# A change to a kernel

A Trainium2 kernel in raw Bass. Each change is traced through the code before it is run; then its result is given, and at the end why.

## The inputs

From the reference program:

~~~python
D_MODEL = 1024
BATCH = 1
SEQ = 512
DEPTH = 1
CTX_LEN = 256
GRID_W = 64
RET_HEADS = 8
RET_DK = 64
RET_DV = 64
QK_WIDTH = RET_HEADS * RET_DK
RET_WIDTH = RET_HEADS * RET_DV
RET_CHUNK = 128
ROPE_PAIRS_PER_AXIS = RET_DK // 4
ROPE_BASE = 10000.0
FNET_GROUPS = 4
FNET_GROUP_DIM = 128
FNET_WIDTH = FNET_GROUPS * FNET_GROUP_DIM
MIX_WIDTH = RET_WIDTH + FNET_WIDTH
Q_OFF = 0
K_OFF = Q_OFF + QK_WIDTH
V_OFF = K_OFF + QK_WIDTH
G_OFF = V_OFF + RET_WIDTH
F_OFF = G_OFF + RET_WIDTH
IN_WIDTH = F_OFF + FNET_WIDTH
PEER_HEADS = 8
PEER_D_KEY = 256
PEER_N_KEYS = 128
PEER_N_EXPERTS = PEER_N_KEYS * PEER_N_KEYS
PEER_TOPK = 16
PEER_BLOCK = 128
N_MOD = 6
EPS = 1e-6
kernel_name = 'hybrid_retention_fnet_peer_dit_layer'
_drawn_inputs = setup_inputs
def setup_inputs(seed: int = 0) -> dict:
    key = jax.random.key(seed)
    ks = jax.random.split(key, 24)
    f32 = jnp.float32
    def nrm(k, shape, scale):
        return jax.random.normal(k, shape, f32) * scale
    def gain(k, shape):
        return 1.0 + 0.05 * jax.random.normal(k, shape, f32)
    base_decay = -(5.0 + jnp.arange(RET_HEADS, dtype=f32)) * np.float32(np.log(2.0))
    return {
        'x': nrm(ks[0], (BATCH, SEQ, D_MODEL), 1.0),
        'c': nrm(ks[1], (BATCH, D_MODEL), 1.0),
        'ctx': nrm(ks[2], (BATCH, CTX_LEN, D_MODEL), 1.0),
        'c_ctx': nrm(ks[3], (D_MODEL,), 1.0),
        'w_ada': nrm(ks[4], (DEPTH, D_MODEL, N_MOD * D_MODEL), 0.5 * D_MODEL ** -0.5),
        'b_ada': nrm(ks[5], (DEPTH, N_MOD * D_MODEL), 0.01),
        'norm_pre_mix': gain(ks[6], (DEPTH, D_MODEL)),
        'norm_post_mix': gain(ks[7], (DEPTH, D_MODEL)),
        'w_in': nrm(ks[8], (DEPTH, D_MODEL, IN_WIDTH), D_MODEL ** -0.5),
        'ret_decay_fwd': base_decay[None, :] + nrm(ks[9], (DEPTH, RET_HEADS), 0.05),
        'ret_decay_bwd': base_decay[None, :] + nrm(ks[10], (DEPTH, RET_HEADS), 0.05),
        'ret_norm_gain': gain(ks[11], (DEPTH, RET_WIDTH)),
        'w_out': nrm(ks[12], (DEPTH, MIX_WIDTH, D_MODEL), MIX_WIDTH ** -0.5),
        'norm_pre_ffn': gain(ks[13], (DEPTH, D_MODEL)),
        'norm_post_ffn': gain(ks[14], (DEPTH, D_MODEL)),
        'peer_w_query': nrm(ks[15], (DEPTH, D_MODEL, PEER_HEADS * PEER_D_KEY), D_MODEL ** -0.5),
        'peer_sub_keys_1': nrm(ks[16], (DEPTH, PEER_N_KEYS, PEER_D_KEY // 2), (PEER_D_KEY // 2) ** -0.5),
        'peer_sub_keys_2': nrm(ks[17], (DEPTH, PEER_N_KEYS, PEER_D_KEY // 2), (PEER_D_KEY // 2) ** -0.5),
        'peer_u': nrm(ks[18], (DEPTH, PEER_N_EXPERTS, D_MODEL), D_MODEL ** -0.5),
        'peer_v': nrm(ks[19], (DEPTH, PEER_N_EXPERTS, D_MODEL), D_MODEL ** -0.5),
    }
def setup_inputs(seed=0):
    import zlib
    import numpy as np
    out = dict(_drawn_inputs(seed))
    spreads = {}
    factors = {'norm_post_ffn': 3.984}
    for name, (base, spread) in spreads.items():
        noise = np.random.default_rng([zlib.crc32(name.encode()), seed]).standard_normal(out[name].shape)
        drawn = base * np.exp(spread * noise) if base else spread * noise
        out[name] = jnp.asarray(drawn.astype(out[name].dtype))
    for name, factor in factors.items():
        out[name] = (out[name] * factor).astype(out[name].dtype)
    return out
~~~

## The kernel

This version passes the check below. Parts that the changes do not touch are left out, as marked.

~~~python
from contextlib import ExitStack
import math
import numpy as np
import concourse.bass as bass
from concourse import mybir
F32 = mybir.dt.float32
F32R = mybir.dt.float32r
U32 = mybir.dt.uint32
F16 = mybir.dt.float16
ALU = mybir.AluOpType
ACT = mybir.ActivationFunctionType
AX = mybir.AxisListType.X
P = 128
D = 1024
KC = D // P
N = 512
TB = N // P
NCTX = 256
CB = NCTX // P
GRID_W = 64
HEADS = 8
# ... lines 22 to 29 left out
PICKS = PH * TOPK
KEYS = 128
EB = 128
# ... lines 33 to 42 stand in the diff
X_BANKS = (2, 3, 4, 5, 6, 7, 2, 3)
X_EARLY = 6
ACT_COLUMNS = (2, 4, 6)
# ... lines 46 to 67 left out
G_EARLY = 9
# ... lines 69 to 99 left out
def gathers_at():
# ... lines 101 to 103 left out
    first = []
# ... lines 105 to 109 left out
C_C, C_BADA, C_NPM, C_NPF, C_POST, C_RET, C_DECP, C_DECH, C_END = 0, 16, 64, 72, 80, 96, 100, 108, 124
ROPE_KINDS = 6
# ... lines 112 to 117 left out
def plan_units():
    units = []
    for piece in (1, 2, 4, 0, 3):
        units += [("in", piece * W512, j) for j in range(4)]
# ... lines 122 to 128 stand in the diff
    es = ExitStack()
    with es:
        def sem(name):
            return es.enter_context(nc.semaphore(name))
        base = 16896
        K = 1024
        rA = base
        rC = rA + 32 * K
        rH = rC + 16 * K
        rD = rH + 8 * K
        rE = rD + 16 * K
        rJ = rE + 32 * K
        rF = rJ + 16 * K
        rG = rF + 16 * K
        rB = rG + 16 * K
        rI = rB + 16 * K
        rS = rI + 16 * K
        small_at = [rS]
        def at(name, offset, shape, dt=F32):
            return nc.alloc_sbuf_tensor_at(name, [P] + shape, dt, offset=offset)
        def small(name, shape, dt=F32):
            size = 4 * int(np.prod(shape))
            t = at(name, small_at[0], shape, dt)
            small_at[0] += -(-size // 64) * 64
            assert small_at[0] <= 229344
            return t
        hT_hi = at("hT_hi", rA, [KC, N], F32R)
        hT_lo = at("hT_lo", rA + 16 * K, [KC, N], F32R)
        q_dec = at("q_dec", rF, [2, 2, N])
        dec_rows = at("dec_rows", rJ + 12 * K, [PAIRS, 2, P])
        ck_w = [at("ck_w_fwd", rB + 12 * K, [CB, W512]), at("ck_w_bwd", rJ + 8 * K, [CB, W512])]
        k_w = [at("k_w_fwd", rB, [TB - 1, W512]), at("k_w_bwd", rB + 6 * K, [TB - 1, W512])]
        state = [at("state_fwd", rE + 16 * K, [TB, PAIRS, P]), at("state_bwd", rE + 24 * K, [TB, PAIRS, P])]
        xs = at("xs", rC, [TB, D])
        tab_raw = at("tab_raw", rC, [T_END])
# ... lines 164 to 177 stand in the diff
        cxT = at("cxT", rB + 8 * K, [KC, NCTX])
        gate = at("gate", rH, [TB, W512])
        gg_mix = at("gg_mix", rA + 24 * K, [D])
        gg_last = at("gg_last", rH + 4 * K, [D])
        raw = at("raw", rD, [RAW, D])
# ... lines 183 to 185 left out
        rows = [at(f"rows{i}", row_at[i], [D]) for i in range(G_EARLY)]
# ... lines 187 to 195 left out
        cx = at("cx", rJ + 8 * K, [CB, D])
# ... lines 197 to 211 left out
        cT_hi = at("cT_hi", rB, [KC, NCTX], F32R)
        cT_lo = at("cT_lo", rB + 8 * K, [KC, NCTX], F32R)
# ... lines 214 to 236 left out
        grp_g = at("grp_g", rF, [BUFS, GRP, ND])
        grp_w = at("grp_w", rF + 24 * K, [BUFS, CHUNKS, GRP, CHUNK])
        x2_back = at("x2_back", rI, [TB, D])
        fin = at("fin", rA, [TB, D])
        fin_sq = at("fin_sq", rD, [D])
        colp = small("colp", [C_END])
# ... lines 243 to 256 stand in the diff
        lg = small("lg", [24])
        lgt = small("lgt", [6, 24])
        ck_pos = small("ck_pos", [2, CB])
        ck_dec = small("ck_dec", [2, CB, HEADS])
        delta = small("delta", [P])
        r_fwd = small("r_fwd", [P])
# ... lines 263 to 268 left out
        row_start = small("row_start", [TOPK])
        low_bits = small("low_bits", [1], U32)
        cp = small("cp", [PICKS], U32)
        sm = small("sm", [TB * PH])
        ids = small("ids", [PICKS], U32)
        sp_w = small("sp_w", [PICKS])
# ... lines 275 to 304 stand in the diff
        qk_tr, qk_taken = sem("qk_tr"), sem("qk_taken")
        dft1_done, y_r, y_l, dft2_done, four_r, four_l = (
            sem("dft1_done"), sem("y_r"), sem("y_l"), sem("dft2_done"), sem("four_r"), sem("four_l"))
# ... lines 308 to 341 left out
        def unit_src(n):
            kind, c0, j = units[n]
            src = dram_k[kind].rearrange("(c p) n -> p c n", p=P)
# ... lines 345 to 370 left out
        @block.sync
        def _(sp):
            def load_unit(n):
# ... lines 374 to 385 stand in the diff
                    sp.dma_start(x2[:], x.rearrange("(b p) d -> p b d", p=P)).then_inc(x_again, 16)
                if n == RAW:
                    sp.dma_start(rope_sb[:], rope).then_inc(tail_in, 16)
                    sp.dma_start(keys_sb[:], keys).then_inc(tail_in, 16)
                load_unit(n)
            sp.wait_ge(xn_done, 10)
            sp.dma_start(x2_dram.rearrange("(b p) d -> p b d", p=P), x2[:]).then_inc(x2_out, 16)
            def load_u(b):
                if b >= U_RING:
                    sp.wait_ge(u_lo, b - U_RING + 1)
# ... lines 396 to 443 left out
        def _(pool):
# ... lines 445 to 465 left out
            pool.memset(row_start[:, 0:1], 0.0).then_inc(iotas, 1)
            for i0, i1, at0, width in ((1, 4, 16, 8), (4, 8, 40, 4), (8, 16, 56, 1)):
# ... lines 468 to 475 stand in the diff
                pool.dma_start(part_w[u % PART_RING][:], w_ada[kc * P:(kc + 1) * P, (2 + g) * D:(3 + g) * D],
                               ).then_inc(part_in[u % PART_RING], 16)
# ... lines 478 to 480 left out
            def rest(b):
                pool.wait_ge(u_hi, b + 1)
                pool.tensor_tensor(ws_lo[b % 2][:], blk_raw[b % U_RING][:], ws_hi[b % 2][:].bitcast(F32),
                                   ALU.subtract).then_inc(u_lo, 1)
# ... lines 485 to 503 left out
        def _(act):
            act.dma_start(colp[:], cols).then_inc(cols_in, 16)
            act.dma_start(ident[:], ident_in).then_inc(ident_ld, 16)
            act.wait_ge(cols_in, 16)
# ... lines 508 to 560 stand in the diff
                    act.wait_ge(*unit_used(s - 2))
                elif s >= SPLIT:
                    act.wait_ge(*unit_used(s - SPLIT))
                act.activation(ws_hi[slot(s)][:], raw[:, n % RAW, :], ACT.Copy).then_inc(split_hi, 1)
            def take_piece(p):
# ... lines 566 to 568 left out
                for tb in (2, 3, 0, 1) if p == 2 else range(TB):
                    src = ps[:, x_banks[p][tb], :]
                    dst = [k_sb[:, tb, :], v_sb[:, tb, :], (low if tb < 2 else up_hi)[:, tb % 2, :], q_sb[:, tb, :]][p]
                    act.activation(dst, src, ACT.Copy).then_inc(proj_taken, 1)
                for cb in range(CB if p < 2 else 0):
# ... lines 574 to 597 stand in the diff
                    act.activation(lgt[:, 0, :], colp[:, C_DECP:C_END], ACT.Exp).then_inc(lg_act, 1)
                if p == 1:
# ... lines 600 to 602 left out
                    act.activation(tab_hi[:], tab_raw[:], ACT.Copy).then_inc(dft_r, 1)
                if p == 3:
# ... lines 605 to 609 left out
                    act.wait_ge(part_done, parts)
# ... lines 611 to 625 left out
            def round_y(g):
                for t in range(2):
# ... lines 628 to 630 left out
                    act.activation(y_hi[:, g % 2, t, 0:FT], ps[:, 2 * g + t, 0:FT], ACT.Copy).then_inc(y_r, 1)
            def round_four(g):
                act.wait_ge(dft2_done, g + 1)
                act.activation(four_hi[:, g, 0:HALF], ps[:, 2 * g, 0:HALF], ACT.Copy)
                act.activation(four_hi[:, g, HALF:N], ps[:, 2 * g, N - 1:HALF - 1:-1], ACT.Copy).then_inc(four_r, 1)
# ... lines 636 to 638 left out
            round_y(2)
            round_four(1)
# ... lines 641 to 647 stand in the diff
                act.activation(ret_sq[:, c2 % 2, :], ps[:, 2 * c2 + 1, :], ACT.Square).then_inc(rsq_done, 1)
            def root_ret(c2):
                act.wait_ge(rms_done, c2 + 1)
                act.activation(ret_rs[:, c2, :], ret_rs[:, c2, :], ACT.Sqrt).then_inc(rrt_done, 1)
            def round_ret(c2):
                act.wait_ge(mixr_done, c2 + 1)
                act.activation(ret_hi[:, c2, :], mix_r[:, c2, :], ACT.Copy).then_inc(ret_r, 1)
            def take_gain(i):
                act.wait_ge(gg_sum, i + 1)
                act.activation((gg_last if i // 2 else gg_mix)[:, i % 2 * 512:i % 2 * 512 + 512], ps[:, GAIN_BANKS[i], :],
# ... lines 658 to 672 stand in the diff
            round_ret(0)
            round_ret(1)
            round_unit(23)
# ... lines 676 to 680 left out
            def square_y(tb, h):
# ... lines 682 to 684 left out
                act.activation(junk2[:, 0, 0:512], ps[:, 2 * tb + h, :], ACT.Square,
                               accum_out=ss[:, 2 * tb + h:2 * tb + h + 1]).then_inc(ysq_done, 1)
# ... lines 687 to 689 left out
            def square_x(tb):
                for h in range(2):
# ... lines 692 to 694 left out
                    act.activation(junk2[:, 1, 0:512], x2[:, tb, h * 512:h * 512 + 512], ACT.Square,
                                   accum_out=ss[:, 8 + 2 * tb + h:9 + 2 * tb + h]).then_inc(xsq_done, 1)
            def root_x(tb):
                act.wait_ge(xms_done, tb + 1)
                act.activation(rs[:, 4 + tb:5 + tb], rs[:, 4 + tb:5 + tb], ACT.Sqrt, scale=1.0 / D).then_inc(xrt_done, 1)
            for tb in range(TB):
# ... lines 701 to 703 left out
                if tb >= 2:
                    round_unit(26 + tb)
                square_x(tb)
                root_x(tb)
            take_gain(2)
            take_gain(3)
# ... lines 710 to 716 stand in the diff
                    last.then_inc(full_hi, 1)
                else:
                    act.wait_ge(full_done, full_count(m))
                    act.activation(hT_hi[:, m, :], full2[:, m, :], ACT.Copy).then_inc(full_hi, 1)
            def take_q(m):
# ... lines 722 to 724 left out
                act.activation(q_t[:, m % 2, :], ps[:, Q_BANKS[m % 2], :], ACT.Copy).then_inc(q_taken, 1)
# ... lines 726 to 756 left out
            def take_w(q):
# ... lines 758 to 761 left out
                for r in range(2):
                    t0 = TOK_STEP * k + 4 * r
                    src = ps[:, 2 + r, :].rearrange("p (t b) -> p b t", t=4)
# ... lines 765 to 800 left out
            for b in range(EB):
# ... lines 802 to 806 left out
                if b % GRP == 0 and b // GRP + BUFS - 1 < GROUPS_V:
                    if b // GRP + BUFS - 1 == GROUPS_V - 1:
                        for half in range(2):
                            act.wait_ge(g_out[half], 16 * (EB // 2))
                    load_group(b // GRP + BUFS - 1)
            act.wait_ge(v_lo, EB)
            for i, tb in enumerate(FIN_ORDER):
                for h in range(2):
# ... lines 815 to 819 left out
                    act.activation(fin_sq[:, 0:512], ps[:, 2 * tb + h, :], ACT.Square,
                                   accum_out=ss[:, 2 * tb + h:2 * tb + h + 1]).then_inc(ysq_done, 1)
                act.wait_ge(yms_done, TB + i + 1)
# ... lines 823 to 840 stand in the diff
                dve.reciprocal(rs[:, first:first + count], rs[:, first:first + count]).then_inc(rs_done, 1)
                dve.wait_ge(rs_done, i + 1)
# ... lines 843 to 908 stand in the diff
                    dve.wait_ge(part_in[u % PART_RING], 16 * (u // PART_RING + 1))
                    if kc == 0:
                        dve.tensor_scalar(part_acc[g][:], part_w[u % PART_RING][:], csil[:, kc, 0:1], None,
                                          ALU.mult).then_inc(part_done, 1)
                    else:
# ... lines 914 to 926 stand in the diff
                    s = tb % 2
                    src = t[:, tb, :].rearrange("p (h a r) -> p h a r", h=HEADS, a=2)
                    one = rope_tmp[:, s, 0, :].rearrange("p (h a r) -> p h a r", h=HEADS, a=2)
                    two = rope_tmp[:, s, 1, :].rearrange("p (h a r) -> p h a r", h=HEADS, a=2)
                    def table(k):
                        return rope_sb[:, tb, kind + k, :].unsqueeze(1).broadcast_to([P, HEADS, 32])
# ... lines 933 to 936 left out
                    for a in range(2):
                        dve.tensor_tensor(one[:, :, a, :], src[:, :, a, :], table(0), ALU.mult).then_inc(rope_step, 1)
                        dve.tensor_tensor(two[:, :, a, :], src[:, :, 1 - a, :], table(1 + a), ALU.mult).then_inc(rope_step, 1)
                    dve.wait_ge(rope_step, rsteps[0] + 4)
                    dve.tensor_tensor(t[:, tb, :], rope_tmp[:, s, 0, :], rope_tmp[:, s, 1, :], ALU.add).then_inc(rope_step, 1)
# ... lines 942 to 1169 left out
            for tb in range(TB):
# ... lines 1171 to 1176 left out
                dve.reciprocal(rs[:, tb:tb + 1], rs[:, tb:tb + 1]).then_inc(yrs_done, 1)
                dve.wait_ge(yrs_done, tb + 1)
                dve.wait_ge(y_scaled, 2 * tb + 2)
                for h in range(2):
                    part = slice(h * 512, h * 512 + 512)
                    dve.scalar_tensor_tensor(x2[:, tb, part], out_tmp[:, tb, part], rs[:, tb:tb + 1], x2[:, tb, part],
                                             ALU.mult, ALU.add).then_inc(x2_done, 1)
                if tb >= 2:
                    rest_unit(26 + tb)
                sum_x(tb)
# ... lines 1187 to 1193 stand in the diff
                    rest_unit(30)
                if m:
                    rest_of(hT_lo[:, m - 1, :], full2[:, m - 1, :], hT_hi[:, m - 1, :], 2 * KC + m - 1)
# ... lines 1197 to 1239 left out
            def search(tb, k, between):
                if tb not in TOP_ORDER[0:2]:
                    best_keys((tb,), (k,), [(h, a) for h in range(PH) for a in range(2)], between)
                first, second = tv[k][:, 0, :, :], tv[k][:, 1, :, :]
# ... lines 1244 to 1385 left out
            for i, tb in enumerate(FIN_ORDER):
# ... lines 1387 to 1393 left out
                dve.scalar_tensor_tensor(rs[:, tb:tb + 1], ss[:, 2 * tb:2 * tb + 1], D * EPS, ss[:, 2 * tb + 1:2 * tb + 2],
                                         ALU.add, ALU.add).then_inc(yms_done, 1)
                gained(1)
                dve.wait_ge(yrt_done, TB + i + 1)
                dve.reciprocal(rs[:, tb:tb + 1], rs[:, tb:tb + 1]).then_inc(yrs_done, 1)
                dve.wait_ge(yrs_done, TB + i + 1)
                dve.wait_ge(y_scaled, 2 * TB + 2 * i + 2)
                for h in range(2):
                    part = slice(h * 512, h * 512 + 512)
                    dve.scalar_tensor_tensor(fin[:, tb, part], fin[:, tb, part], rs[:, tb:tb + 1], x2_back[:, tb, part],
                                             ALU.mult, ALU.add).then_inc(fin_done, 1)
        @block.tensor
        def _(pe):
            def split_mm(o, lh, ll, rh, rl, start, stop):
                pe.matmul(o, lh, rh, start=start, stop=False, skip_group_check=True)
                pe.matmul(o, lh, rl, start=False, stop=False, skip_group_check=True)
                return pe.matmul(o, ll, rh, start=False, stop=stop, skip_group_check=True)
# ... lines 1411 to 1472 stand in the diff
                return hi, lo
            def transpose_pair(m):
                if m >= 4:
                    pe.wait_ge(qk_taken, m - 3)
                for tb in range(TB):
                    src = (k_sb if m < 4 else q_sb)[:, tb, (m % 4) * P:(m % 4 + 1) * P]
                    last = pe.transpose(ps[:, m % 4, tb * P:(tb + 1) * P], src, ident[:])
                last.then_inc(qk_tr, 1)
            def sum_parts(first, last):
                if first == 0:
                    pe.wait_ge(part_done, parts)
# ... lines 1484 to 1518 left out
            for p in range(n_proj):
                for j in range(4):
                    s = 4 * p + j
                    pe.wait_ge(split_lo, s + 1)
                    if p == 4 and j in (1, 2):
                        states(j - 1)
# ... lines 1525 to 1538 stand in the diff
                        if p == 4 and j == 0 and r == 0:
                            pe.wait_ge(mod2_step, 1)
# ... lines 1541 to 1564 left out
            def dft1(g):
                col = slice(g * P, (g + 1) * P)
                for t in range(2):
                    bank = 2 * g + t
# ... lines 1569 to 1614 left out
            def outputs(c2):
                bank = ps[:, 2 * c2 + 1, :]
                pe.wait_ge(qd_done, 2 * c2 + 2)
                pe.wait_ge(st_taken, 4 * TB)
                for d in range(2):
                    for c in range(TB):
                        tok = slice(c * P, (c + 1) * P)
                        pe.matmul(bank[:, tok], state[d][:, c if d == 0 else TB - 1 - c, c2, :],
                                  q_dec[:, c2 % 2, d, tok], start=d == 0 and c == 0, stop=False,
                                  skip_group_check=True)
# ... lines 1625 to 1663 left out
            def out_part(s, tb, start, stop):
                half, j = OUT_UNITS[s - 20]
                hi, lo = unit_k(s)
# ... lines 1667 to 1719 left out
            def query_part(m, kc):
                s = 28 + m
                hi = ws_hi[slot(s)][:].rearrange("p (c n) -> p c n", c=KC)
                lo = ws_lo[slot(s)][:].rearrange("p (c n) -> p c n", c=KC)
# ... lines 1724 to 1752 left out
            def products(b, p, free):
# ... lines 1754 to 1756 left out
                hi = ws_hi[p][:].rearrange("p (c n) -> p c n", c=KC)
                lo = ws_lo[p][:].rearrange("p (c n) -> p c n", c=KC)
# ... lines 1759 to 1828 left out
def tables():
    rows = N // GRID_W
# ... lines 1831 to 1838 left out
    rope = np.ascontiguousarray(kinds.reshape(TB, P, ROPE_KINDS, 32).transpose(1, 0, 2, 3))
# ... lines 1840 to 1846 left out
    small = np.concatenate([np.cos(a), -np.sin(a), np.sin(a)], axis=1) / 256.0
# ... lines 1848 to 1853 left out
    fourier = np.concatenate([big, small, perm[0], perm[1], odd], axis=1)
    return rope, np.ascontiguousarray(fourier.astype(f)), np.eye(P, dtype=f)
def layout(x, c, ctx, c_ctx, w_ada, b_ada, norm_pre_mix, norm_post_mix, w_in, ret_decay_fwd, ret_decay_bwd,
# ... lines 1857 to 1861 left out
    dec = np.stack([np.asarray(ret_decay_fwd)[0], np.asarray(ret_decay_bwd)[0]])
    dec_pairs = np.repeat(dec.reshape(2, PAIRS, 2).transpose(2, 0, 1).reshape(2, 2 * PAIRS), DH, axis=0)
    dec_heads = np.broadcast_to(dec.reshape(1, 2 * HEADS), (P, 2 * HEADS))
    cols = np.concatenate([cc, col(b_ada[0], 6 * KC), col(norm_pre_mix[0], KC), col(norm_pre_ffn[0], KC),
                           col(norm_post_mix[0], KC), col(norm_post_ffn[0], KC), col(ret_norm_gain[0], PAIRS), dec_pairs,
# ... lines 1867 to 1874 stand in the diff
def kernel(**inputs):
    import concourse.bacc as bacc
    from concourse.bass_utils import run_bass_kernel_spmd
    nc = bacc.Bacc("TRN2", target_bir_lowering=False, num_devices=1)
    arrays = {n: np.ascontiguousarray(a) for n, a in layout(**inputs).items()}
# ... lines 1880 to 1887 left out
~~~

## The check

Each version is built for the chip and then run in the instruction-level simulator with its race detector on. The run must end, and the outputs must be finite and agree with the reference within bounds. A version can fail by a data race, a semaphore race, a deadlock, NaN or inf, wrong values, a read of memory that it has not written, or a refusal by the build. The simulator fills memory that was never written with NaN and refuses most reads of bytes that still belong to an earlier tile. The race detector takes semaphore waits and drains, with what follows from them, as order. Queue order serves between TensorE's matmuls and transposes, except in the row-tile case below; on another engine it does not order a compute instruction's write after an earlier compute instruction's read, whatever the distance. It also counts as data races, when nothing orders them, two engines on one PSUM bank and 32-partition quadrant, reads included; two matmuls from different row tiles of one tiling mode into one bank and quadrant; and two Pool instructions in which different Q7 cores both read or both write the same 16 partitions, the cores being counted from each operand's start partition. A wait on an engine's compute instruction covers its earlier compute instructions. Most reads of SBUF or PSUM bytes last written under another tensor's name are refused, padding included.

## Change 1, to the kernel above

~~~diff
--- before.py
+++ after.py
@@ -33,10 +33,7 @@
 NEG = -3.0e38
 RAW = 4
 SPLIT = 4
-ADA_WHOLE = 2
-ADA_HALVES = 2
-WARM = 12
-KEEP = 2
+WARM = 9
 PART_RING = 4
 OUT_UNITS = ((0, 2), (0, 3), (1, 2), (1, 3), (0, 0), (0, 1), (1, 0), (1, 1))
 Q_BANKS = (0, 1)
@@ -122,7 +119,7 @@
     units += [("out", half * W512, j) for half, j in OUT_UNITS]
     units += [("q", c * P, 0) for c in range(2 * PH)]
     return units
-def build(nc, x, ctxt, cols, w_ada, w_in, w_out, w_q, keys, u_t, u_nat, v_nat, rope, fourier, ident_in,
+def build(nc, x, ctxt, cols, ada_mix, w_ada, w_in, w_out, w_q, keys, u_t, u_nat, v_nat, rope, fourier, ident_in,
           out, g_dram, w_dram, x2_dram):
     units = plan_units()
     n_units = len(units)
@@ -164,14 +161,10 @@
         tab_lo = at("tab_lo", rC, [T_END], F32R)
         tab_hi = at("tab_hi", rC + 8 * K, [T_END], F32R)
         x2 = at("x2", rC, [TB, D])
-        ada_w = [at(f"ada_w{k}", rE + 8 * K * k if k < 4 else rF + 8 * K * (k - 4), [2 * D]) for k in range(KC)]
-        ada_hi = [None] * ADA_WHOLE + [at(f"ada_hi{i + ADA_WHOLE}", (rA, rA + 8 * K, rB, rH, rJ, rA)[i], [2 * D], F32R)
-                                       for i in range(KC - ADA_WHOLE)]
-        ada_lo = [None] * ADA_WHOLE + [at(f"ada_lo{k}", rE + 8 * K * k if k < 4 else rF + 8 * K * (k - 4), [2 * D], F32R)
-                                       for k in range(ADA_WHOLE, KC)]
-        mod_rows = at("mod_rows", rI, [2 * D])
-        junk_x = at("junk_x", rA + 16 * K, [D])
-        part_w = [at(f"part_w{i}", (rJ + 8 * K, rJ + 12 * K, rI + 8 * K, rI + 12 * K)[i], [D]) for i in range(PART_RING)]
+        ada_at = (rF, rF + 8 * K, rG, rG + 8 * K, rJ, rI + 8 * K, rI, rH)
+        ada_w = [at(f"ada_w{kc}", ada_at[kc], [KC, 2, P]) for kc in range(KC)]
+        junk_x = at("junk_x", rA + 12 * K, [D])
+        part_w = [at(f"part_w{i}", (rI + 8 * K, rI + 12 * K, rJ + 8 * K, rJ + 12 * K)[i], [D]) for i in range(PART_RING)]
         part_acc = [at(f"part_acc{g}", (rH if g < 2 else rF) + 4 * K * (g % 2), [D]) for g in range(4)]
         diag = [at("diag0", rG + 8 * K, [D]), at("diag1", rB + 8 * K, [D])]
         xT = at("xT", rA + 16 * K, [KC, N])
@@ -243,14 +236,12 @@
         ident = small("ident", [P])
         rope_sb = small("rope_sb", [TB, ROPE_KINDS, 32])
         csil = small("csil", [KC, 4])
-        csil_r = small("csil_r", [KC, 4], F32R)
         ones = small("ones", [P])
         mod2 = small("mod2", [4, KC])
         mod2_a = small("mod2_a", [KC])
         keys_sb = small("keys_sb", [2, KEYS])
         mod_a = small("mod_a", [KC, 2])
         mod_b = small("mod_b", [2 * KC, 2])
-        mod_t = small("mod_t", [2 * KC, 2])
         ss = small("ss", [16])
         rs = small("rs", [8])
         blocks = small("blocks", [P])
@@ -275,30 +266,30 @@
         sp_act = small("sp_act", [PICKS])
         sp_coef = small("sp_coef", [PICKS])
         guard = small("guard", [1])
-        junk = at("junk", rJ + 4 * K, [D])
+        junk = at("junk", rA + 8 * K, [D])
         full2 = at("full2", rI, [KC, N])
         junk2 = at("junk2", rB, [2, D])
         ps = es.enter_context(nc.psum_tensor("ps", [P, 8, 512], F32))
         y_banks = ps[:].rearrange("p (t h) n -> p t (h n)", h=2)
         wide = y_banks[:, TB - 1, :]
+        ada_sums = [ps[:, 5 if kc == 1 else 7, NCTX:NCTX + 4].rearrange("p (s t) -> p s t", s=2) for kc in range(KC)]
         eq = ps[:, 2:6, :].rearrange("p b n -> p (b n)").rearrange("p (h k a) -> p h k a", h=PH, k=TOPK)
-        cols_in, ident_ld, x_in, cx_in = sem("cols_in"), sem("ident_ld"), sem("x_in"), sem("cx_in")
+        cols_in, ident_ld, cx_in = sem("cols_in"), sem("ident_ld"), sem("cx_in")
+        x_in = [sem(f"x_in{tb}") for tb in range(TB)]
         tail_in, dft_in, x_again = sem("tail_in"), sem("dft_in"), sem("x_again")
         ada_in = [sem(f"ada_in{k}") for k in range(KC)]
         part_in = [sem(f"part_in{i}") for i in range(PART_RING)]
         raw_in = [sem(f"raw_in{i}") for i in range(RAW)]
-        ada_r, ada_l = sem("ada_r"), sem("ada_l")
         ada_used, split_hi, split_lo, split_used = (
             sem("ada_used"), sem("split_hi"), sem("split_lo"), sem("split_used"))
         iotas, silu_done, lg_step = sem("iotas"), sem("silu_done"), sem("lg_step")
-        ada_done, rows_out, modc_done, part_done = sem("ada_done"), sem("rows_out"), sem("modc_done"), sem("part_done")
+        part_done = sem("part_done")
         mod2_sum, mod2_step, diag_done, gg_sum = sem("mod2_sum"), sem("mod2_step"), sem("diag_done"), sem("gg_sum")
-        xt_taken, ct_taken = sem("xt_taken"), sem("ct_taken")
         lg_act = sem("lg_act")
         mod_step = sem("mod_step")
         sq_done, ms_done, rt_done, rs_done = sem("sq_done"), sem("ms_done"), sem("rt_done"), sem("rs_done")
         xn_done = sem("xn_done")
-        tr_done, full_done, full_hi, full_lo = sem("tr_done"), sem("full_done"), sem("full_hi"), sem("full_lo")
+        tr_done, ctr_done, full_done, full_hi, full_lo = sem("tr_done"), sem("ctr_done"), sem("full_done"), sem("full_hi"), sem("full_lo")
         proj_taken, f_rest, rope_step = sem("proj_taken"), sem("f_rest"), sem("rope_step")
         turned = sem("turned")
         dft_r, dft_l = sem("dft_r"), sem("dft_l")
@@ -374,12 +365,21 @@
                 if n >= RAW:
                     sp.wait_ge(split_lo, n - RAW + 1)
                 sp.dma_start(unit_dst(n), unit_src(n)).then_inc(raw_in[n % RAW], 16)
-            sp.dma_start(xs[:], x.rearrange("(b p) d -> p b d", p=P)).then_inc(x_in, 16)
+            def load_ada(kc):
+                sp.dma_start(ada_w[kc][:], ada_mix[kc:kc + 1, :, :].rearrange("a p n -> p (a n)")).then_inc(ada_in[kc], 16)
+            for tb in range(TB):
+                sp.dma_start(xs[:, tb, :], x[tb * P:(tb + 1) * P, :]).then_inc(x_in[tb], 16)
+            load_ada(0)
+            load_unit(0)
             sp.dma_start(cx[:], ctxt.rearrange("(b p) d -> p b d", p=P)).then_inc(cx_in, 16)
-            for kc in range(KC):
-                sp.dma_start(ada_w[kc][:], w_ada[kc * P:(kc + 1) * P, 0:2 * D]).then_inc(ada_in[kc], 16)
-            for n in range(n_units):
+            for j in range(1, RAW):
+                load_ada(2 * j - 1)
+                load_ada(2 * j)
+                load_unit(j)
+            load_ada(KC - 1)
+            for n in range(RAW, n_units):
                 if n == 8:
+                    sp.wait_ge(tr_done, KC)
                     sp.dma_start(tab_raw[:], fourier).then_inc(dft_in, 16)
                 if n == 20 + RAW:
                     sp.wait_ge(dft2_done, GROUPS)
@@ -468,8 +468,10 @@
                 pool.iota(row_start[:, i0:i1], [[width, i1 - i0]], base=at0, channel_multiplier=0,
                           allow_small_or_imprecise_dtypes=True).then_inc(iotas, 1)
             pool.iota(low_bits[:], [[0, 1]], base=15, channel_multiplier=0).then_inc(iotas, 1)
-            pool.wait_ge(tr_done, 2 * KC)
+            pool.wait_ge(ada_used, 6)
             for u in range(parts):
+                if u == 2:
+                    pool.wait_ge(ctr_done, KC)
                 if u >= PART_RING:
                     pool.wait_ge(part_done, u - PART_RING + 1)
                 g, kc = divmod(u, KC)
@@ -508,53 +510,23 @@
             act.wait_ge(iotas, 1)
             act.activation(csil[:, :, 0:2], colp[:, C_C:C_BADA].rearrange("p (c t) -> p c t", t=2),
                            ACT.Silu).then_inc(silu_done, 1)
-            act.wait_ge(silu_done, 1)
-            act.activation(csil_r[:, :, 0:2], csil[:, :, 0:2], ACT.Copy).then_inc(silu_done, 1)
-            def squares(srcs, first):
-                for m, (src, bank) in enumerate(srcs):
-                    if first + m:
-                        act.wait_ge(sq_done, first + m)
-                    act.activation(junk[:], src, ACT.Square, accum_out=ss[:, bank:bank + 1]).then_inc(sq_done, 1)
             act.activation(guard[:], csil[:, 0, 2:3], ACT.Sqrt)
-            act.wait_ge(x_in, 16)
-            squares([(xs[:, tb, :], tb) for tb in range(2)], 0)
+            def square(src, bank, done):
+                if done:
+                    act.wait_ge(sq_done, done)
+                act.activation(junk[:], src, ACT.Square, accum_out=ss[:, bank:bank + 1]).then_inc(sq_done, 1)
+            act.wait_ge(x_in[0], 16)
+            square(xs[:, 0, :], 0, 0)
+            act.wait_ge(x_in[2], 16)
+            square(xs[:, 2, :], 2, 1)
             act.wait_ge(ms_done, 3)
             act.activation(rs[:, 0:TB], ss[:, 0:TB], ACT.Sqrt).then_inc(rt_done, 1)
-            act.wait_ge(cx_in, 16)
-            squares([(cx[:, tb, :], TB + tb) for tb in range(CB)], 2)
-            act.wait_ge(ms_done, 4)
-            act.activation(rs[:, TB:TB + CB], ss[:, TB:TB + CB], ACT.Sqrt).then_inc(rt_done, 1)
             def round_full(src, dst, m):
                 act.wait_ge(full_done, m + 1)
                 act.activation(dst, src, ACT.Copy).then_inc(full_hi, 1)
-            def take_x(kc):
-                act.wait_ge(tr_done, 2 * kc + 1)
-                act.activation(xT[:, kc, :], ps[:, 4 + 2 * kc % 4, :], ACT.Copy).then_inc(xt_taken, 1)
-            def round_ada(kc, cols=slice(0, 2 * D)):
-                act.wait_ge(ada_in[kc], 16)
-                if kc == KC - 1:
-                    act.wait_ge(ada_used, ADA_WHOLE + 1)
-                act.activation(ada_hi[kc][:, cols], ada_w[kc][:, cols], ACT.Copy).then_inc(ada_r, 1)
-            take_x(0)
-            take_x(1)
-            round_ada(2)
-            take_x(2)
-            take_x(3)
-            round_ada(3)
-            round_ada(4)
-            take_x(4)
-            take_x(5)
-            round_ada(5)
-            round_ada(6)
-            take_x(6)
-            take_x(7)
-            for half in range(ADA_HALVES):
-                round_ada(KC - 1, slice(half * D, half * D + D))
             def round_unit(n):
                 s = n
                 raw_ready(act, n)
-                if s < SPLIT:
-                    act.wait_ge(ada_used, s + 1)
                 if 20 <= s < 20 + SPLIT:
                     act.wait_ge(ret_done, 2 if s == 20 else PAIRS)
                 elif s in (18, 19):
@@ -574,24 +546,31 @@
                     src = ps[:, c_banks[p][cb], :]
                     act.activation([ck_sb, cv_sb][p][:, cb, :], src, ACT.Copy,
                                    scale=[DH ** -0.5, 1.0][p]).then_inc(proj_taken, 1)
+            def round_column(kc, context):
+                if context:
+                    round_full(cxT[:, kc, :], cT_hi[:, kc, :], 2 * kc + 1)
+                else:
+                    round_full(xT[:, kc, :], hT_hi[:, kc, :], 2 * kc)
             round_unit(0)
-            act.wait_ge(ada_used, KC)
-            act.activation(mod_rows[0:4, 0:D], ps[0:4, 0:2, :].rearrange("p a n -> p (a n)"),
-                           ACT.Copy).then_inc(rows_out, 1)
-            act.wait_ge(ada_done, 1)
-            act.activation(mod_rows[0:4, D:3 * 512], ps[0:4, 2, :], ACT.Copy).then_inc(rows_out, 1)
+            round_column(0, False)
+            act.wait_ge(cx_in, 16)
+            square(cx[:, 0, :], TB, 2)
+            act.wait_ge(ms_done, 5)
+            act.activation(rs[:, TB:TB + CB], ss[:, TB:TB + CB], ACT.Sqrt).then_inc(rt_done, 1)
+            for kc in range(KC):
+                round_column(kc, True)
+                if kc + 1 < KC:
+                    round_column(kc + 1, False)
+                if kc % 2 == 0 and kc < KC - 2:
+                    round_unit(kc // 2 + 1)
             for p in range(n_proj):
                 for j in range(4):
                     if p == n_proj - 1 and j == 2:
                         act.wait_ge(expo_done, HEADS)
                         act.activation(mask[:], mask[:], ACT.Exp).then_inc(mask_done, 1)
                         take_piece(p - 1)
-                    if p or j:
+                    if p:
                         round_unit(4 * p + j)
-                    if p == 0:
-                        for kc in range(2 * j, 2 * j + 2):
-                            round_full(xT[:, kc, :], hT_hi[:, kc, :], 2 * kc)
-                            round_full(cxT[:, kc, :], cT_hi[:, kc, :], 2 * kc + 1)
                 if 0 < p < n_proj - 1:
                     take_piece(p - 1)
                 if p == 0:
@@ -641,7 +620,7 @@
             round_y(3)
             round_four(2)
             round_four(3)
-            def square(c2):
+            def square_ret(c2):
                 act.wait_ge(ret_done, c2 + 1)
                 if c2 >= 2:
                     act.wait_ge(rsum_done, c2 - 1)
@@ -658,15 +637,15 @@
                                ACT.Copy).then_inc(gg_step, 1)
             act.wait_ge(dft1_done, 8)
             take_gain(0)
-            square(0)
+            square_ret(0)
             root_ret(0)
-            square(1)
+            square_ret(1)
             round_unit(20)
             root_ret(1)
-            square(2)
+            square_ret(2)
             take_gain(1)
             root_ret(2)
-            square(3)
+            square_ret(3)
             round_unit(21)
             round_unit(22)
             root_ret(3)
@@ -710,7 +689,7 @@
             round_unit(30)
             for m in range(KC):
                 if m in ACT_COLUMNS:
-                    act.wait_ge(tr_done, 2 * KC + m + 1)
+                    act.wait_ge(tr_done, KC + m + 1)
                     for dst in (full2[:, m, :], hT_hi[:, m, :]):
                         last = act.activation(dst, ps[:, X_BANKS[m], :], ACT.Identity, bias=mod2[:, 1, m:m + 1],
                                               scale=mod2_a[:, m:m + 1])
@@ -823,18 +802,15 @@
                 act.activation(rs[:, tb:tb + 1], rs[:, tb:tb + 1], ACT.Sqrt, scale=1.0 / D).then_inc(yrt_done, 1)
         @block.vector
         def _(dve):
-            dve.wait_ge(silu_done, 2)
-            dve.tensor_tensor(csil_r[:, :, 2:4], csil[:, :, 0:2], csil_r[:, :, 0:2].bitcast(F32),
-                              ALU.subtract).then_inc(silu_done, 1)
-            dve.wait_ge(x_in, 16)
-            for tb in (2, 3):
-                if tb == 3:
-                    dve.wait_ge(ms_done, 1)
-                dve.tensor_tensor_reduce(junk_x[:], xs[:, tb, :], xs[:, tb, :], 1.0, 0.0, ALU.mult, ALU.add,
-                                         ss[:, tb:tb + 1]).then_inc(ms_done, 1)
-            def scaled(i, t, first, count):
-                dve.wait_ge(sq_done, 2 * i + 2)
-                dve.wait_ge(ms_done, 2 + i)
+            dve.wait_ge(silu_done, 1)
+            def square(src, bank, done):
+                if done:
+                    dve.wait_ge(ms_done, done)
+                dve.tensor_tensor_reduce(junk_x[:], src, src, 1.0, 0.0, ALU.mult, ALU.add,
+                                         ss[:, bank:bank + 1]).then_inc(ms_done, 1)
+            def scaled(i, t, first, count, by_act, by_dve):
+                dve.wait_ge(sq_done, by_act)
+                dve.wait_ge(ms_done, by_dve)
                 dve.tensor_scalar(ss[:, first:first + count], ss[:, first:first + count], 1.0 / D, EPS, ALU.mult,
                                   ALU.add).then_inc(ms_done, 1)
                 dve.wait_ge(rt_done, i + 1)
@@ -843,66 +819,40 @@
                 for tb in range(count):
                     dve.tensor_scalar(t[:, tb, :], t[:, tb, :], rs[:, first + tb:first + tb + 1], None,
                                       ALU.mult).then_inc(xn_done, 1)
-            scaled(0, xs, 0, TB)
-            scaled(1, cx, TB, CB)
+            dve.wait_ge(x_in[1], 16)
+            square(xs[:, 1, :], 1, 0)
+            dve.wait_ge(x_in[3], 16)
+            square(xs[:, 3, :], 3, 1)
+            scaled(0, xs, 0, TB, 2, 2)
             steps = [0]
             def lgs(ins):
                 steps[0] += 1
                 ins.then_inc(lg_step, 1)
                 dve.wait_ge(lg_step, steps[0])
-            def modulation(bank, bada, gain):
-                rows = ps[:, bank, 0:8 * KC].rearrange("p (c t) -> p c t", t=4)
-                bias = colp[:, bada:bada + 2 * KC].unsqueeze(2).broadcast_to([P, 2 * KC, 2])
-                dve.tensor_tensor(mod_t[:], rows[:, :, 0:2], bias, ALU.add).then_inc(mod_step, 1)
-                dve.wait_ge(mod_step, 1)
-                dve.tensor_tensor(mod_b[:], rows[:, :, 2:4], mod_t[:], ALU.add).then_inc(mod_step, 1)
-                dve.wait_ge(mod_step, 2)
-                dve.scalar_tensor_tensor(mod_a[:], mod_b[:, KC:2 * KC, :], 1.0,
-                                         colp[:, gain:gain + KC].unsqueeze(2).broadcast_to([P, KC, 2]),
-                                         ALU.add, ALU.mult).then_inc(mod_step, 1)
-                dve.wait_ge(mod_step, 3)
-            def take_context(kc):
-                dve.wait_ge(tr_done, 2 * kc + 2)
-                dve.tensor_copy(cxT[:, kc, :], ps[:, 4 + (2 * kc + 1) % 4, 0:NCTX]).then_inc(ct_taken, 1)
-            def rest_ada(kc, half=0, cols=slice(0, 2 * D)):
-                dve.wait_ge(ada_r, kc - ADA_WHOLE + 1 + half)
-                dve.tensor_tensor(ada_lo[kc][:, cols], ada_w[kc][:, cols], ada_hi[kc][:, cols].bitcast(F32),
-                                  ALU.subtract).then_inc(ada_l, 1)
-            for kc in range(4):
-                take_context(kc)
-            rest_ada(2)
-            rest_ada(3)
-            take_context(4)
-            take_context(5)
-            for kc in range(4, KC - 1):
-                rest_ada(kc)
-            for half in range(ADA_HALVES):
-                rest_ada(KC - 1, half, slice(half * D, half * D + D))
-            take_context(6)
-            take_context(7)
-            dve.wait_ge(ada_done, 1)
-            dve.wait_ge(rows_out, 1)
-            dve.tensor_copy(mod_rows[0:4, 3 * 512:2 * D], ps[0:4, 3, :]).then_inc(rows_out, 1)
             def rest_unit(n):
                 dve.wait_ge(split_hi, n + 1)
                 dve.tensor_tensor(ws_lo[slot(n)][:], raw[:, n % RAW, :], ws_hi[slot(n)][:].bitcast(F32),
                                   ALU.subtract).then_inc(split_lo, 1)
-            rest_unit(0)
-            dve.wait_ge(modc_done, 1)
-            modulation(4, C_BADA, C_NPM)
+            def modulation(kc):
+                dve.wait_ge(ada_used, kc + 1)
+                dve.tensor_tensor(mod_b[:, kc::KC, :], ada_sums[kc],
+                                  colp[:, C_BADA + kc:C_BADA + 2 * KC:KC].unsqueeze(2).broadcast_to([P, 2, 2]),
+                                  ALU.add).then_inc(mod_step, 1)
+                dve.wait_ge(mod_step, 2 * kc + 1)
+                dve.tensor_scalar(mod_a[:, kc, :], mod_b[:, KC + kc, :], 1.0, colp[:, C_NPM + kc:C_NPM + kc + 1], ALU.add,
+                                  ALU.mult).then_inc(mod_step, 1)
+                dve.wait_ge(mod_step, 2 * kc + 2)
+            def modulated(kc, context):
+                t, src = ((xT, ps[:, 6, :]), (cxT, ps[:, 7, 0:NCTX]))[context]
+                dve.wait_ge((tr_done, ctr_done)[context], kc + 1)
+                dve.tensor_scalar(t[:, kc, :], src, mod_a[:, kc, context:context + 1], mod_b[:, kc, context:context + 1],
+                                  ALU.mult, ALU.add).then_inc(full_done, 1)
             def rest_of(dst, src, hi, m):
                 dve.wait_ge(full_hi, m + 1)
                 dve.tensor_tensor(dst, src, hi.bitcast(F32), ALU.subtract).then_inc(full_lo, 1)
-            def modulated(kc):
-                for m, t in ((2 * kc, xT), (2 * kc + 1, cxT)):
-                    if kc == 0:
-                        dve.wait_ge(xt_taken, KC)
-                        dve.wait_ge(ct_taken, KC)
-                    dve.tensor_scalar(t[:, kc, :], t[:, kc, :], mod_a[:, kc, m % 2:m % 2 + 1],
-                                      mod_b[:, kc, m % 2:m % 2 + 1], ALU.mult, ALU.add).then_inc(full_done, 1)
-            def modulated_rest(kc):
-                for m, t, hi, lo in ((2 * kc, xT, hT_hi, hT_lo), (2 * kc + 1, cxT, cT_hi, cT_lo)):
-                    rest_of(lo[:, kc, :], t[:, kc, :], hi[:, kc, :], m)
+            def modulated_rest(kc, context):
+                t, hi, lo = ((xT, hT_hi, hT_lo), (cxT, cT_hi, cT_lo))[context]
+                rest_of(lo[:, kc, :], t[:, kc, :], hi[:, kc, :], 2 * kc + context)
             def add_parts(i):
                 for u in part_group(i):
                     g, kc = divmod(u, KC)
@@ -914,13 +864,22 @@
                         dve.wait_ge(part_done, u)
                         dve.scalar_tensor_tensor(part_acc[g][:], part_w[u % PART_RING][:], csil[:, kc, 0:1],
                                                  part_acc[g][:], ALU.mult, ALU.add).then_inc(part_done, 1)
-            for j in range(4):
-                modulated(2 * j)
-                modulated_rest(2 * j)
-                modulated(2 * j + 1)
-                modulated_rest(2 * j + 1)
-                if j < 3:
-                    rest_unit(j + 1)
+            modulation(0)
+            modulated(0, 0)
+            rest_unit(0)
+            modulated_rest(0, 0)
+            dve.wait_ge(cx_in, 16)
+            square(cx[:, 1, :], TB + 1, 3)
+            scaled(1, cx, TB, CB, 3, 4)
+            for kc in range(KC):
+                modulated(kc, 1)
+                modulated_rest(kc, 1)
+                if kc + 1 < KC:
+                    modulation(kc + 1)
+                    modulated(kc + 1, 0)
+                    modulated_rest(kc + 1, 0)
+                if kc % 2 == 0 and kc < KC - 2:
+                    rest_unit(kc // 2 + 1)
             rsteps = [0]
             def rope(t, kind, tbs):
                 for tb in tbs:
@@ -1187,7 +1146,7 @@
             scaled_x(TB - 1)
             for m in range(KC + 1):
                 if m < KC and m not in ACT_COLUMNS:
-                    dve.wait_ge(tr_done, 2 * KC + m + 1)
+                    dve.wait_ge(tr_done, KC + m + 1)
                     dve.tensor_scalar(full2[:, m, :], ps[:, X_BANKS[m], :], mod2_a[:, m:m + 1], mod2[:, 1, m:m + 1],
                                       ALU.mult, ALU.add).then_inc(full_done, 1)
                 if m == 3:
@@ -1411,62 +1370,30 @@
             def keep_busy(count):
                 for _ in range(count):
                     pe.matmul(ps[:, 7, :], ones[:], ones[:, 0:1].broadcast_to([P, 512]), start=True, stop=True)
-            def ada_chunk(kc):
+            def ada_products(kc):
                 pe.wait_ge(ada_in[kc], 16)
-                for n in range(4):
-                    last = pe.matmul(ps[0:4, n, :], csil[:, kc, :], ada_w[kc][:, n * 512:(n + 1) * 512],
-                                     start=kc == 0, stop=False, skip_group_check=True)
+                if kc >= 2:
+                    pe.wait_ge(full_done, 2 * kc)
+                for s in range(2):
+                    for k in range(KC):
+                        last = pe.matmul(ada_sums[kc][:, s, :], ada_w[kc][:, k, s, :], csil[:, k, 0:2], start=k == 0,
+                                         stop=k == KC - 1, skip_group_check=True)
                 last.then_inc(ada_used, 1)
-            def ada_split(kc):
-                halves = ADA_HALVES if kc == KC - 1 else 1
-                for half in range(halves):
-                    cols = range(half * 4 // halves, (half + 1) * 4 // halves)
-                    pe.wait_ge(ada_r, kc - ADA_WHOLE + 1 + half)
-                    for n in cols:
-                        pe.matmul(ps[0:4, n, :], csil_r[:, kc, :], ada_hi[kc][:, n * 512:(n + 1) * 512], start=False,
-                                  stop=False, skip_group_check=True)
-                    pe.wait_ge(ada_l, kc - ADA_WHOLE + 1 + half)
-                    for n in cols:
-                        last = pe.matmul(ps[0:4, n, :], csil_r[:, kc, :], ada_lo[kc][:, n * 512:(n + 1) * 512],
-                                         start=False, stop=kc == KC - 1, skip_group_check=True)
-                    if half < halves - 1:
-                        last.then_inc(ada_used, 1)
-                last.then_inc(ada_used if kc < KC - 1 else ada_done, 1)
-            def transposed(kc):
-                for m in (2 * kc, 2 * kc + 1):
-                    if m < 2:
-                        pe.wait_ge(xn_done, (TB, TB + CB)[m])
-                    if m >= 4:
-                        pe.wait_ge(ct_taken if m % 2 else xt_taken, kc - 1)
-                    for tb in range(CB if m % 2 else TB):
-                        src = (cx if m % 2 else xs)[:, tb, kc * P:(kc + 1) * P]
-                        last = pe.transpose(ps[:, 4 + m % 4, tb * P:(tb + 1) * P], src, ident[:])
-                    last.then_inc(tr_done, 1)
+            def transposed(kc, context):
+                if kc:
+                    pe.wait_ge(full_done, 2 * kc - 1 + 2 * context)
+                else:
+                    pe.wait_ge(xn_done, (TB, TB + CB)[context])
+                for tb in range(CB if context else TB):
+                    src = (cx if context else xs)[:, tb, kc * P:(kc + 1) * P]
+                    last = pe.transpose(ps[:, 6 + context, tb * P:(tb + 1) * P], src, ident[:])
+                last.then_inc((tr_done, ctr_done)[context], 1)
             pe.wait_ge(iotas, 2)
             keep_busy(WARM)
             pe.wait_ge(silu_done, 1)
-            ada_chunk(0)
+            ada_products(0)
             pe.wait_ge(ident_ld, 16)
-            for kc in range(4):
-                transposed(kc)
-            ada_chunk(1)
-            transposed(4)
-            transposed(5)
-            pe.wait_ge(silu_done, 3)
-            ada_split(2)
-            ada_split(3)
-            transposed(6)
-            transposed(7)
-            for kc in range(4, KC):
-                ada_split(kc)
-            pe.wait_ge(xt_taken, KC - 1)
-            for ch in range(2 * KC):
-                if ch % KC == 0:
-                    pe.wait_ge(rows_out, 1 if ch == 0 else 3)
-                last = pe.transpose(ps[:, 4, 4 * ch:4 * ch + 4], mod_rows[0:4, ch * P:(ch + 1) * P], ident[0:4, 0:4])
-            last.then_inc(modc_done, 1)
-            pe.wait_ge(ct_taken, KC)
-            keep_busy(KEEP)
+            transposed(0, 0)
             def unit_k(s):
                 hi = ws_hi[slot(s)][:].rearrange("p (c n) -> p c n", c=2)
                 lo = ws_lo[slot(s)][:].rearrange("p (c n) -> p c n", c=2)
@@ -1525,14 +1452,29 @@
                     hi, lo = unit_k(s)
                     rows_of = [(hT_hi, hT_lo, tb, x_banks[p][tb]) for tb in range(TB)]
                     rows_of += [(cT_hi, cT_lo, cb, c_banks[p][cb]) for cb in range(len(c_banks[p]))]
-                    for kk in range(2 if p == 0 else 0):
-                        kc = 2 * j + kk
-                        for r, (th, tl, tb, bank) in enumerate(rows_of):
-                            if r in (0, TB):
-                                pe.wait_ge(full_lo, 2 * kc + 1 + r // TB)
-                            last = split_mm(ps[:, bank, :], th[:, kc, tb * P:(tb + 1) * P],
-                                            tl[:, kc, tb * P:(tb + 1) * P], hi[:, kk, :], lo[:, kk, :], kc == 0,
-                                            kc == KC - 1)
+                    def row_product(kc, r):
+                        th, tl, tb, bank = rows_of[r]
+                        return split_mm(ps[:, bank, :], th[:, kc, tb * P:(tb + 1) * P], tl[:, kc, tb * P:(tb + 1) * P],
+                                        hi[:, kc % 2, :], lo[:, kc % 2, :], kc == 0, kc == KC - 1)
+                    for kc in range(2 * j, 2 * j + 2) if p == 0 else ():
+                        if kc:
+                            transposed(kc, 1)
+                            if kc + 1 < KC:
+                                transposed(kc + 1, 0)
+                        pe.wait_ge(full_lo, 2 * kc + 1)
+                        for r in range(TB):
+                            if kc and r == 2 and kc + 1 < KC:
+                                ada_products(kc + 1)
+                            row_product(kc, r)
+                        if kc == 0:
+                            transposed(1, 0)
+                            ada_products(1)
+                            transposed(0, 1)
+                        pe.wait_ge(full_lo, 2 * kc + 2)
+                        for r in range(TB, TB + CB):
+                            if kc == 0 and r == TB + 1:
+                                pe.wait_ge(mod_step, 3)
+                            last = row_product(kc, r)
                     for r, (th, tl, tb, bank) in enumerate(rows_of if p else ()):
                         if j == 0 and bank_free[p][r]:
                             pe.wait_ge(proj_taken, bank_free[p][r])
@@ -1867,8 +1809,10 @@
                            dec_heads], axis=1)
     keys = np.stack([np.asarray(peer_sub_keys_1)[0].T, np.asarray(peer_sub_keys_2)[0].T], axis=1)
     u_t = np.asarray(peer_u)[0].reshape(EB, P, KC, P).transpose(0, 3, 2, 1).reshape(EB, P, D)
+    ada = np.asarray(w_ada)[0]
+    ada_mix = ada[:, 0:2 * D].reshape(KC, P, 2, KC, P).transpose(3, 1, 0, 2, 4).reshape(KC, P, 2 * D)
     rope, fourier, ident = tables()
-    return {"x": np.asarray(x)[0], "ctxt": np.asarray(ctx)[0], "cols": cols, "w_ada": np.asarray(w_ada)[0],
+    return {"x": np.asarray(x)[0], "ctxt": np.asarray(ctx)[0], "cols": cols, "ada_mix": ada_mix, "w_ada": ada,
             "w_in": np.asarray(w_in)[0], "w_out": np.asarray(w_out)[0],
             "w_q": np.asarray(peer_w_query)[0], "keys": keys, "u_t": u_t, "u_nat": np.asarray(peer_u)[0], "v_nat": np.asarray(peer_v)[0],
             "rope": rope, "fourier": fourier, "ident_in": ident}
~~~

### Trace

1. The hunks in order.
- Constants: `WARM` becomes 9; the ADA constants and `KEEP` go.
- `build` gains `ada_mix`.
- `ada_w[kc]` is [KC, 2, P], 8 KiB each, at rF, rF+8K, rG, rG+8K, rJ, rI+8K, rI, rH. `junk` and `junk_x` move to rA+8K and rA+12K. The `part_w` order is swapped.
- `csil_r` and `mod_t` are dropped.
- `ada_sums` is added: bank 5 for kc=1, otherwise bank 7, columns 256:260. `x_in` becomes four semaphores and `ctr_done` is new.
- SP: x in four loads, ada and units interleaved, `tr_done` >= 8 before `tab_raw`.
- Pool: `ada_used` >= 6, then `ctr_done` >= 8 at u=2.
- ACT and DVE: squares shared 3/3, per-column modulation, units 0..3 woven in.
- PE: `ada_products`, one transpose bank per stream, products of piece 0 interleaved.
- `layout`: `ada_mix`. The later `tr_done` waits use KC.

2. Host layout. `reshape(KC, P, 2, KC, P).transpose(3, 1, 0, 2, 4)` gives (output chunk, p, input chunk k, section s, q). The free index is k*256 + s*128 + q, exactly `ada_w[kc][:, k, s, :]`. Stationary [128,128] and moving `csil[:, k, 0:2]` give [128,2], contracted over p and summed over k. The sums are right, shift at s=0 and scale at s=1. The DMA source is [P, 2048] and the destination [P, 8, 2, 128]; both are contiguous with 2048 elements per partition. Whether the builder insists on equal ranks is not printed; this stays a small risk.

3. SBUF overlap. rJ holds ada_w4 at 0..8K and `cx` at 8..16K: disjoint. `junk` covers `hT_hi` chunks 4 and 5, `junk_x` chunks 6 and 7, and `xT` starts at rA+16K. ACT's last junk write is the third `sq_done`. Before rounding column 4 it has waited `ms_done` >= 5, and DVE raised that after `sq_done` >= 3 and `ms_done` >= 4. Both scratch writes are therefore finished before `hT_hi` takes those bytes.

4. Statistics counts. DVE: xs1 gives `ms_done` 1, xs3 gives 2, and the scaling of `ss[:, 0:4]` gives 3 after `sq_done` 2. ACT waits 3 and takes the root. Then `square(cx[:, 1, :], TB + 1, 3)` gives 4 and the second scaling 5. ACT gives `sq_done` 3 from cx0 and waits 5. In-place scaling of xs follows the ACT reads through `sq_done` 2 and DVE's own through `ms_done` 2; cx has 3 and 4. Each x block load reaches DVE by its own wait or through ACT's. Columns 4 and 5 of `ss` are the two that `scaled(1, cx, TB, CB, 3, 4)` reads. No missing increment.

5. Order of full columns. DVE issues x0, c0, x1, c1, ..., c7, so `full_done` is 2kc+1 for x and 2kc+2 for context. ACT's `round_column` follows the same order with m = 2kc and 2kc+1. `rest_of` waits `full_hi` m+1 and PE waits `full_lo` 2kc+1 and 2kc+2. The lo write lands on `xT`/`cxT` bytes that ACT has finished reading, since `full_hi` is waited. Totals remain 16, which suits the later counts.

6. Bank 6. `transposed(kc, 0)` waits 2kc-1, which is `modulated(kc-1, 0)`. kc=1 waits 1; kc=4 waits 7; kc=7 waits 13. Each is the preceding read of bank 6, so the write follows it.

7. Bank 7. Can a transpose or sum land while DVE reads? `ada_products(0)` follows the warm matmuls on PE. DVE reads it in `modulation(0)`; `transposed(0, 1)` waits `xn_done` 6, later on DVE. For kc=1, `transposed(1, 1)` waits 3, after c0's read at 2. For kc=2, `ada_products(2)` waits `full_done` 4, which is c1. `transposed(2, 1)` waits 5, and `modulated(2, 0)` comes after `modulation(2)`. For kc=7 the values are 14 and 15. Each wait covers DVE's earlier instructions, so bank accesses alternate.

8. Bank 5 for kc=1. Does `start` clear an open accumulation? The Trainium skill's PSUM page says a first matmul clears bits over the whole bank in the quadrants written. `ada_products(1)` is issued after rows 0..3 of kc=0 and before rows 4 and 5. The values of `x_banks[0]` and `c_banks[0]` are left out. The wait `if kc == 0 and r == TB + 1: pe.wait_ge(mod_step, 3)` stands just before the second context row, which fits bank 5 being that row's. Its group then opens afterwards with `start`, and `mod_step` 3 is the bank-5 read by `modulation(1)`. Within `ada_sums`, s=0 completes before s=1 starts; clearing leaves data.

9. Modulation operands. `mod_b[:, kc::KC, :]` names kc and kc+8; the bias slice 16+kc:32:8 names two entries, at kc=7 columns 23 and 31. All three shapes are [P,2,2]. Only `ada_sums` is in PSUM. `mod_a` reads `mod_b[:, KC + kc, :]` after 2kc+1; its readers wait 2kc+2. `colp` reaches DVE through `silu_done` 1. These are legal and initialised.

10. Deadlock at the start. PE waits `split_lo` 1: DVE needs modulation(0), transpose x0 and ACT's unit 0, all issued without it. PE then emits x rows, x1, ada 1 and c0. DVE continues to c0, then modulation(1), which needs `ada_used` 2, so the `mod_step` 3 wait can be met. At kc=1 PE needs `full_done` 3; `modulated(1, 0)` needs x1's transpose, already issued.

11. Deadlock in the middle and at the end. At j=1 `split_lo` 2 comes from `rest_unit(1)` after DVE's kc=0 trip, which needs x1 only. At j=2 `split_lo` 3 follows the kc=2 trip, needing x3 and ada 3; both were issued at PE kc=2. At j=3 x5 and ada 5 came at kc=4. ACT rounds units at the same places. At kc=7 there is no new x column or product. SP's `tr_done` 8 at n=8 comes from x7 at PE kc=6, using units 0..3 only: it cannot hold itself up.

12. Reuse and removed waits. `part_w0` and `part_w1` cover ada_w5; `ada_used` >= 6 closes that. `part_w2` and `part_w3` cover cx; `ctr_done` >= 8 closes it. `part_acc0` and `part_acc1` in rH cover ada_w7. The column loop, which holds `modulation(7)`'s wait of `ada_used` 8, is printed right after the definition of `add_parts`; the calls themselves are left out. `tab_raw` overwrites xs only after all x transposes. The old `ada_used` wait in ACT's `round_unit` guarded rE, which no ada tile uses now. The waits for `xt_taken` and `ct_taken` go with SBUF copies that no longer exist; before piece 1 PE has waited `full_lo` 16, so banks 6 and 7 are free.

13. Weighing. No certain fault emerges. The riskiest new access is the bank-7 sharing between context transposes and ada sums, closed by `pe.wait_ge(full_done, 2 * kc)` and by the 2kc+1 wait in `transposed`. Residual doubt lies in the unprinted bank lists and the DMA rank difference. The forecast is a pass.

Verdict before the run: it passes the check (chance of passing: 86 in 100).

### Result

The version passed the check.

## Why change 1 passed

A near version failed with a data race:

~~~text
RaceCondition: Single-core race (core 0)
WRITE(tab_raw_60) without proper synchronization with prior op READ(xs_59) which is PE instruction #232, but this WRITE is only synchronized with PE instructions through #217. The current op is SDMA packets on HWDGE queue of SP (qSPDynamicHW) engines 0,1,2,3,4,5,6,7,8,9,10,11,12,13,14,15 (#23 on engine 0).
Prior Instruction I-8226 :  PE Matmult wait:S[full_done]>=11 out=[dt.float32@ps_set+3072:[[4096, 128], [1, 128]]] in=[dt.float32@ident_173_set:[[128, 128], [1, 128]], dt.float32@xs_59_set+768:[[4096, 128], [1, 128]]] start_tensor_calc=True stop_tensor_calc=True is_transpose=True tile_size=(128, 128) tile_position=(0, 0) 
[cut]
~~~

From that version to this one:

~~~diff
--- before.py
+++ after.py
@@ -380,4 +380,5 @@
             for n in range(RAW, n_units):
                 if n == 8:
+                    sp.wait_ge(tr_done, KC)
                     sp.dma_start(tab_raw[:], fourier).then_inc(dft_in, 16)
                 if n == 20 + RAW:
~~~

The weak place is `tab_raw`, which starts at `rC` like `xs`. The load comes at n = 8, when SP has already passed unit 7's `sp.wait_ge(split_lo, n - RAW + 1)`, that is `split_lo` 4. That increment is `rest_unit(3)`, which DVE issues at the end of its kc = 4 trip. By then DVE has waited for x column 5, so six x transposes are covered, but not columns 6 and 7, which PE now issues inside piece 0.

The near version lacked `sp.wait_ge(tr_done, KC)`. Its message names a PE transpose waiting `full_done` >= 11, which is `transposed(6, 0)` (2·6 − 1), reading `xs` at offset 768 = 6·128. The write of `tab_raw` was synchronized only through PE instruction #217, and the read is #232. With the wait, the first eight increments of `tr_done` precede the DMA, and they come only from `transposed(kc, 0)`, the x transposes; the later ones, waited for as `KC + m + 1`, come afterwards.

In the kernel before the change the same load was protected by `dve.wait_ge(xt_taken, KC)`, which stood before `rest_unit(1)`. The deciding rule comes from the message: a DMA's write over bytes that another engine still has to read must be ordered after that read, by waits or drains and what follows from them. The DMA page adds that DMA engines do not wait on semaphores, so the issuing queue must.

On a chip. No chip run of this version is shown, and a pass in the simulator leaves that open.

The trace in hindsight. Step 12 decided it: "`tab_raw` overwrites xs only after all x transposes". Step 11 showed that this wait cannot block itself. Neither worked out that `split_lo` 4 alone covers only x columns 0 to 5, and step 13 named bank 7 as the riskiest access instead.

Step 11 is false in "which needs x1 only": the kc = 0 trip also waits `ctr_done` 1 and `ada_used` 2. PE issues both in j = 0, so the conclusion stands.

Step 8 rested on the left-out bank lists, and step 12's words on rE partly on unprinted slots. The pass settles both for the simulator, with step 2's doubt about DMA rank.

To carry over. When transposes are moved later, into a loop of products, check each DMA that reuses their source buffer: count which of the transposes its existing waits still cover, and look for a wait on the last one.
